# A change to a kernel

A Trainium2 kernel in Tile. Each change is traced through the code before it is run; then its result is given, and at the end why.

## The inputs

From the reference program:

~~~python
D_MODEL = 1024
BATCH = 1
SEQ = 1024
DEPTH = 1
D_MIX = D_MODEL
GROUP_WIDTH = D_MIX // 4
POOL_WINDOWS = (2, 4, 8, 16)
POOL_GROUP = GROUP_WIDTH // len(POOL_WINDOWS)
SCONV_K = 3
SSD_D_INNER = GROUP_WIDTH
SSD_HEAD_DIM = 64
SSD_HEADS = SSD_D_INNER // SSD_HEAD_DIM
SSD_GROUPS = 2
SSD_STATE = 128
SSD_CONV_K = 4
SSD_CHUNK = 128
SSD_CONV_DIM = SSD_D_INNER + 2 * SSD_GROUPS * SSD_STATE
S5_WIDTH = GROUP_WIDTH
S5_GROUP = 16
S5_GROUPS = S5_WIDTH // S5_GROUP
S5_STATE = 64
MLP_HIDDEN = 4 * D_MODEL
EPS = 1e-6
IN_SPLITS = (GROUP_WIDTH,
             GROUP_WIDTH, GROUP_WIDTH, GROUP_WIDTH,
             SSD_D_INNER, SSD_CONV_DIM, SSD_HEADS,
             S5_WIDTH)
D_IN_PROJ = sum(IN_SPLITS)
IN_SPLIT_IDX = tuple(int(v) for v in np.cumsum(IN_SPLITS)[:-1])
kernel_name = "hymba_style_pool_conv_ssd_s5_hybrid"
f32 = jnp.float32
_first_inputs = setup_inputs
_narrow_inputs = setup_inputs
~~~

The reference program's inputs, by name, type and shape:

~~~text
x: float32 [1, 1024, 1024]
c: float32 [1, 1024]
norm_mix_w: float32 [1, 1024]
norm_mlp_w: float32 [1, 1024]
ada_w: float32 [1, 1024, 6144]
ada_b: float32 [1, 6144]
w_in: float32 [1, 1024, 2308]
pool_w: float32 [1, 4, 64, 64]
pool_scale: float32 [1, 256]
sconv_w: float32 [1, 3, 256]
ssd_conv_w: float32 [1, 4, 768]
ssd_conv_b: float32 [1, 768]
ssd_dt_bias: float32 [1, 4]
ssd_a_log: float32 [1, 4]
ssd_d: float32 [1, 4]
s5_a_re: float32 [1, 16, 64]
s5_a_im: float32 [1, 16, 64]
s5_log_step: float32 [1, 16]
s5_b_re: float32 [1, 16, 64, 16]
s5_b_im: float32 [1, 16, 64, 16]
s5_c_re: float32 [1, 16, 16, 64]
s5_c_im: float32 [1, 16, 16, 64]
s5_d: float32 [1, 256]
s5_glu_w: float32 [1, 256, 256]
s5_glu_b: float32 [1, 256]
branch_norm_w: float32 [1, 1024]
w_out: float32 [1, 1024, 1024]
mlp_w1: float32 [1, 1024, 4096]
mlp_w2: float32 [1, 4096, 1024]
final_norm_w: float32 [1024]
~~~

## The kernel

This version passes the check below. Parts that the changes do not touch are left out, as marked.

~~~python
import math
from contextlib import ExitStack
import numpy as np
import concourse.bass as bass
import concourse.tile as tile
from concourse import mybir
from concourse._compat import with_exitstack
F32 = mybir.dt.float32
F32R = mybir.dt.float32r
BF16 = mybir.dt.bfloat16
I32 = mybir.dt.int32
AF = mybir.ActivationFunctionType
ALU = mybir.AluOpType
ADD, SUB, MUL = ALU.add, ALU.subtract, ALU.mult
D = 1024
S = 1024
NB = 8
P = 128
EPS = 1e-6
MAGIC = 12582912.0
LOG2E = 1.4426950408889634
LN2_HI = 0.693145751953125
LN2_LO = math.log(2.0) - LN2_HI
TWO_PI = 2.0 * math.pi
PI_1 = 6.28125
PI_2 = 0.001934051513671875
PI_3 = TWO_PI - PI_1 - PI_2
# ... lines 28 to 38 stand in the diff
for _k, _w in _PK:
    _OFF[_k] = (_n, _w)
# ... lines 41 to 47 stand in the diff
    const = ctx.enter_context(tc.tile_pool(name="const", bufs=1))
    sm = ctx.enter_context(tc.tile_pool(name="sm", bufs=1))
    gp = ctx.enter_context(tc.tile_pool(name="gp", bufs=1))
    wp = ctx.enter_context(tc.tile_pool(name="wp", bufs=1))
    pp = ctx.enter_context(tc.tile_pool(name="pp", bufs=4, space=bass.MemoryType.PSUM))
    dr = ctx.enter_context(tc.tile_pool(name="dr", bufs=1, space=bass.MemoryType.DRAM))
    def gran(name, dt=F32, tag="m"):
        return gp.tile([P, 1024], dt, tag=tag, name=name, bufs=BUFS[tag])
    def half(name, dt=F32, tag="s"):
        return gp.tile([P, 512], dt, tag=tag, name=name, bufs=BUFS[tag])
    def bank(name, tag="ms"):
        return pp.tile([P, 512], F32, tag=tag, name=name)
    def small(name, w):
        return sm.tile([P, w], F32, tag=name, name=name)
    def f(t):
        return t.bitcast(F32)
    def tap(name, ap):
        if dbg is not None and name in dbg:
            SY.dma_start(out=dbg[name], in_=ap)
    H = (slice(0, 512), slice(512, 1024))
    pkt = const.tile([P, NPK], F32, tag="pkt", name="pkt")
    def pv(name, lo=0, hi=None):
        o, w = _OFF[name]
# ... lines 71 to 77 stand in the diff
    xt = [gran(f"x{tb}", tag="x") for tb in range(NB)]
    def load_x(tbs):
        for tb in tbs:
            SY.dma_start(out=xt[tb], in_=x[tb * P:(tb + 1) * P, :])
    load_x(range(4))
    def load_w(src, name):
        t = wp.tile([P, 1024], F32, tag="ws", name=f"ws_{name}", bufs=2)
        SY.dma_start(out=t, in_=src)
        return t
    def split_w(t, name):
        hi = wp.tile([P, 1024], F32R, tag="wh", name=f"wh_{name}", bufs=4)
        lo = wp.tile([P, 1024], F32R, tag="wl", name=f"wl_{name}", bufs=4)
        with tc.high_priority():
# ... lines 91 to 156 stand in the diff
        (eng or V).tensor_tensor(out=o, in0=a, in1=b, op=op)
        return o
    def tsc(a, s1, op0, s2=None, op1=None, o=None):
        if o is None:
            o = tmp(a.shape[1])
        if op1 is None:
            V.tensor_scalar(out=o, in0=a, scalar1=s1, scalar2=None, op0=op0)
# ... lines 164 to 166 left out
    def stt(a, s, b, op0, op1, o=None):
        if o is None:
            o = tmp(a.shape[1])
        V.scalar_tensor_tensor(out=o, in0=a, scalar=s, in1=b, op0=op0, op1=op1)
        return o
    def exp_parts(z):
        n = z.shape[1]
        zc = tsc(z, -87.0, ALU.max, 88.0, ALU.min)
        kf = tsc(zc, LOG2E, MUL, MAGIC, ADD)
        kf = tsc(kf, MAGIC, SUB, o=kf)
# ... lines 177 to 179 left out
        for q in (720.0, 120.0, 24.0, 6.0, 2.0, 1.0):
            stt(p, 1.0 / q, r, ADD, MUL, o=p)
        _cnt[0] += 1
        ki = sm.tile([P, n], I32, tag=f"ti{_cnt[0]}", name=f"ti{_cnt[0]}")
        V.tensor_scalar(out=ki, in0=kf, scalar1=127.0, scalar2=8388608.0, op0=ADD, op1=MUL)
        tk = ki.bitcast(F32)
        return tk, tt(p, tk, MUL)
# ... lines 187 to 193 stand in the diff
        step = ex[:, 0:8]
        R["aexp"] = small("aexp", 4)
        V.tensor_copy(out=R["aexp"], in_=ex[:, 8:12])
        are, aim = pv("are"), pv("aim")
        z = tt(are, step, MUL)
        tk, pt = exp_parts(z)
        mag = tt(tk, pt, ADD)
        mm1 = stt(tk, -1.0, pt, ADD, ADD)
        th = tt(aim, step, MUL)
        kf = tsc(th, 1.0 / TWO_PI, MUL, MAGIC, ADD)
        kf = tsc(kf, MAGIC, SUB, o=kf)
        r = stt(kf, -PI_1, th, MUL, ADD)
# ... lines 206 to 227 left out
        V.reciprocal(out=rden, in_=den)
# ... lines 229 to 236 left out
        V.tensor_copy(out=Lr[:, 8:16], in_=lre)
        V.tensor_copy(out=Li[:, 8:16], in_=lim)
# ... lines 239 to 257 left out
        for _ in range(3):
# ... lines 259 to 271 left out
        def powers(c1, s1, top, nm):
            c_, s_ = small(f"{nm}c", 8 * top), small(f"{nm}s", 8 * top)
            c3, s3 = (t.rearrange("p (q c) -> p q c", q=8) for t in (c_, s_))
            ta, tb = tmp(4 * top), tmp(4 * top)
            V.memset(c3[:, :, 0:1], 1.0)
            V.memset(s3[:, :, 0:1], 0.0)
            V.tensor_copy(out=c3[:, :, 1:2], in_=c1.unsqueeze(2))
            V.tensor_copy(out=s3[:, :, 1:2], in_=s1.unsqueeze(2))
            n = 2
            while n < top:
# ... lines 282 to 284 left out
                a3, b3 = (t[:, 0:8 * w].rearrange("p (q c) -> p q c", q=8) for t in (ta, tb))
                bc = lambda t: t[:, :, n:n + 1].to_broadcast([P, 8, w])
                x0, y0 = c3[:, :, 1:n], s3[:, :, 1:n]
                tt(x0, bc(c3), MUL, o=a3)
                tt(y0, bc(s3), MUL, o=b3)
                tt(a3, b3, SUB, o=c3[:, :, n + 1:2 * n])
                tt(x0, bc(s3), MUL, o=a3)
# ... lines 292 to 295 left out
        def square(c_, s_, co, so):
            stt(s_, 2.0, c_, MUL, MUL, o=so)
            stt(s_, -2.0, s_, MUL, MUL, o=co)
            tsc(co, 1.0, ADD, o=co)
            unit(co, so)
        R["elo"] = powers(c1, s1, 16, "elo")
        c16, s16 = tmp(8), tmp(8)
# ... lines 303 to 308 stand in the diff
    for b in range(2):
        G.dma_start(out=kpad[b][:, :, 0:112], in_=zt[0:32, 0:448].rearrange("p (q t) -> p q t", q=4))
    def s5_large(b):
        (Lr, Li), (fre, fim) = prm["L"], prm["f"]
        q0 = 4 * b
        ar, bd = half(f"s5ar{b}"), half(f"s5bd{b}")
        bbr, bbi, t1, t2, ncim = (ar[:, i * 64:(i + 1) * 64] for i in range(5))
        bdr, bdi = bd[:, 0:128], bd[:, 128:256]
        pq = lambda name: pv(name, q0 * 16, q0 * 16 + 64)
        r3 = lambda t: t.rearrange("p (q h) -> p q h", q=4)
        bq = lambda a: a[:, q0:q0 + 4].unsqueeze(2).to_broadcast([P, 4, 16])
        V.tensor_scalar(out=ncim, in0=pq("cim"), scalar1=-1.0, scalar2=None, op0=MUL)
        V.memset(bd[:, 0:256], 0.0)
        for o, x1, y1, x2, y2, op in ((bbr, fre, "bre", fim, "bim", SUB), (bbi, fre, "bim", fim, "bre", ADD)):
# ... lines 323 to 325 left out
        for o, src in ((bdr, bbr), (bdi, bbi)):
            o4 = o.rearrange("p (q g h) -> p q g h", q=4, g=2)
            for g2 in range(2):
                s_ = slice(64 * g2, 64 * g2 + 64)
                V.tensor_copy(out=o4[s_, :, g2, :], in_=r3(src)[s_])
        Lb = lambda t, lo: (t[:, lo * 8:lo * 8 + 64].rearrange("p (m q) -> p q m", m=8)[:, q0:q0 + 4, :]
                            .unsqueeze(3).to_broadcast([P, 4, 8, 16]))
        Bb = lambda a: r3(a).unsqueeze(2).to_broadcast([P, 4, 8, 16])
# ... lines 334 to 336 left out
        for nm, p1, p2, op in (("r", Lr, Li, SUB), ("i", Li, Lr, ADD)):
# ... lines 338 to 349 left out
        tt(Bb(ncim), Lb(Li, 1), MUL, o=g4(gb_))
        tt(ga, gb_, ADD, o=CPr)
        tt(Bb(ncim), Lb(Lr, 1), MUL, o=g4(ga))
        tt(Bb(pq("cre")), Lb(Li, 1), MUL, o=g4(gb_))
        tt(ga, gb_, SUB, o=CPi)
        kal = half(f"kal{b}")
        ps = bank(f"kps{b}")
# ... lines 357 to 364 left out
        A.copy(out=kal[0:32, :], in_=ps[0:32, :])
        k3 = kal.rearrange("p (q t) -> p q t", q=4)
        V.tensor_tensor(out=k3[0:32, :, 0:16], in0=k3[0:32, :, 0:16], in1=r3(pq("dmat"))[0:32], op=ADD)
        T = []
        SY.dma_start(out=kpad[b][:, :, 112:240], in_=k3[0:32])
        kp = kpad[b]
        for g2 in range(2):
            t = half(f"toep{g2}{b}", tag="t")
            src = bass.AP(tensor=kp.tensor, offset=kp[g2 * 16:g2 * 16 + 16].offset,
# ... lines 374 to 377 left out
        lo = [t[:, q0:q0 + 4, :].unsqueeze(2).to_broadcast([P, 4, 8, 16]) for t in prm["elo"]]
        hi = [t[:, q0:q0 + 4, :].unsqueeze(3).to_broadcast([P, 4, 8, 16]) for t in prm["ehi"]]
        tt(lo[0], hi[0], MUL, o=g4(ga))
        tt(lo[1], hi[1], MUL, o=g4(gb_))
        tt(ga, gb_, SUB, o=ct)
        tt(lo[0], hi[1], MUL, o=g4(ga))
        tt(lo[1], hi[0], MUL, o=g4(gb_))
        tt(ga, gb_, ADD, o=st)
        return WT, (CPr, CPi), T, (ct, st)
    def s5_half(b, tables, Vb, GT):
# ... lines 388 to 405 left out
        tt(pr, ct, MUL, o=t1)
        tt(pi, st, MUL, o=t2)
        tt(t1, t2, ADD, o=Zr)
        tt(pi, ct, MUL, o=t1)
        tt(pr, st, MUL, o=t2)
        tt(t1, t2, SUB, o=Zi)
# ... lines 412 to 418 left out
        for xx, a, c_, op in ((X[0], ct, st, SUB), (X[1], st, ct, ADD)):
# ... lines 420 to 422 left out
            last = V.tensor_tensor(out=q3(xx)[:, :, 1:128], in0=q3(t1)[:, :, 0:127], in1=q3(t2)[:, :, 0:127], op=op)
# ... lines 424 to 426 left out
        for g2 in range(2):
            ps = bank(f"s5y{b}{g2}")
            s_ = slice(64 * g2, 64 * g2 + 64)
# ... lines 430 to 443 left out
        for h in range(2):
            ps = bank(f"s5gp{b}{h}")
            for i4 in range(4):
                i = h * 4 + i4
                PE.transpose(ps[:, i4 * P:(i4 + 1) * P], Gs[:, i * P:(i + 1) * P], ident)
            A.copy(out=gt3[:, h * 4:(h + 1) * 4, :], in_=ps.rearrange("p (i c) -> p i c", i=4))
        return last
    def s5_glu(GT):
        ys = []
        hb = small("hglub", 2)
        glw = half("glw")
        SY.dma_start(out=glw, in_=w_gl)
        A.mul(out=hb, in_=pv("glub"), mul=0.5)
        for h in range(2):
            for mb in range(2):
                ps = bank(f"glu{mb}{h}")
                for k in range(2):
                    PE.matmul(ps, glw[:, k * 256 + mb * P:k * 256 + (mb + 1) * P], GT[k][:, H[h]],
                              start=(k == 0), stop=(k == 1))
                th = half(f"ydt{mb}{h}")
                A.activation(out=th, in_=ps, func=AF.Tanh, scale=0.25, bias=hb[:, mb:mb + 1])
                ys.append(th)
        for h in range(2):
            for mb in range(2):
                g = GT[mb][:, H[h]]
                V.scalar_tensor_tensor(out=g, in0=ys[2 * h + mb], scalar=1.0, in1=g, op0=ADD, op1=MUL)
        return [[t[:, H[h]] for h in range(2)] for t in GT]
    def proj_mm(ps, hi, lo, ub, lb, ks, halves, first, last):
# ... lines 472 to 478 stand in the diff
        del between[:n]
    def proj(m, nm):
        hi, lo = split_w(load_w(w_in[m], nm), nm)
        ps = [bank(f"pj{nm}{h}", "pj") for h in range(2)]
# ... lines 483 to 517 stand in the diff
            V.tensor_tensor(out=t, in0=f(uh[k]), in1=f(ul[k]), op=ADD)
            SY.dma_start(out=dbg["uT"][k], in_=t)
    cvwh, cvbh = small("cvwh", 24), small("cvbh", 6)
# ... lines 521 to 541 stand in the diff
    dts = small("dts", 32)
    dtd = dr.tile([S, 4], F32, tag="dtd", name="dtd")
    uh8 = [t.rearrange("p (c j) -> p j c", j=8) for t in uh]
    ul8 = [t.rearrange("p (c j) -> p j c", j=8) for t in ul]
    for j in range(8):
        ps = bank(f"s5p{j}", "pj")
        o = ps[:, 0:NS]
        for k in range(NB):
            wh, wl = (t[:, (k % 3) * NS:(k % 3 + 1) * NS] for t in s5w[k // 3])
            PE.matmul(o, uh8[k][:, j], wh, start=(k == 0), stop=False)
            PE.matmul(o, uh8[k][:, j], wl, start=False, stop=False)
            PE.matmul(o, ul8[k][:, j], wh, start=False, stop=(k == NB - 1))
        m = 7 - j
        for b in range(2):
            v4 = Vt[b].rearrange("p (g m h) -> p g m h", g=8, m=8)
            A.copy(out=v4[:, :, m, :], in_=ps[:, b * P:(b + 1) * P].rearrange("p (g h) -> p g h", g=8))
        A.copy(out=dts[:, j * 4:(j + 1) * 4], in_=ps[:, 256:260])
    G.dma_start(out=dtd.rearrange("(c j) h -> c (j h)", j=8), in_=dts)
    dtr = small("dtr", 32)
# ... lines 561 to 567 stand in the diff
    tt(r8(dtr), hb8(pv("dtb")), ADD, o=r8(dtx))
    nab = stt(dtx, -1.0, dtx, MUL, ALU.min)
    tk, pt = exp_parts(nab)
    ex = tt(tk, pt, ADD)
    sden = tsc(ex, 2.0, ADD)
    V.reciprocal(out=sden, in_=sden)
    sv = tt(ex, sden, MUL)
# ... lines 575 to 580 left out
    dt = stt(p_, 2.0, rl, MUL, ADD, small("dt", 32))
    adt = tmp(32)
    V.scalar_tensor_tensor(out=r8(adt), in0=r8(dt), scalar=-1.0, in1=hb8(prm["aexp"]), op0=MUL, op1=MUL)
    ah = sm.tile([P, 32], F32R, tag="adth", name="adth")
    al = sm.tile([P, 32], F32R, tag="adtl", name="adtl")
    V.tensor_copy(out=ah, in_=adt)
    V.tensor_tensor(out=al, in0=adt, in1=f(ah), op=SUB)
# ... lines 588 to 590 left out
    ngb = const.tile([P, P], BF16, tag="ngb", name="ngb")
    A.activation(out=mgr, in_=pv("mle"), func=AF.Copy, scale=-1.0, bias=1.0)
    A.copy(out=oner, in_=one)
    onr = oner.to_broadcast([P, P])
    A.activation(out=mgb, in_=pv("mle"), func=AF.Copy, scale=-1.0, bias=1.0)
    A.activation(out=ngb, in_=ident, func=AF.Copy, scale=NEG)
    last = s5_half(0, tables, Vt[0], GT[0])
# ... lines 598 to 606 stand in the diff
    for t2_ in range(4):
        ps = bank(f"zp{t2_}", "pj")
        for e in range(2):
            o = ps[:, e * 256:(e + 1) * 256]
            ts_ = slice((2 * t2_ + e) * P, (2 * t2_ + e + 1) * P)
            for k in range(NB):
                wh, wl = (t[:, (k % 4) * 256:(k % 4 + 1) * 256] for t in zw[k // 4])
                PE.matmul(o, uh[k][:, ts_], wh, start=(k == 0), stop=False)
                PE.matmul(o, uh[k][:, ts_], wl, start=False, stop=False)
                PE.matmul(o, ul[k][:, ts_], wh, start=False, stop=(k == NB - 1))
        t = sz[t2_ // 2][:, H[t2_ % 2]]
        A.activation(out=t, in_=ps, func=AF.Tanh, scale=0.5)
        V.scalar_tensor_tensor(out=t, in0=t, scalar=1.0, in1=ps, op0=ADD, op1=MUL)
    def row_of(s_, nm):
        col = small(f"{nm}c", 8)
        tt(mod[:, s_ * 8:s_ * 8 + 8], pv("ada_b", s_ * 8, s_ * 8 + 8), ADD, o=col)
        row = gran(nm, tag="g5")
        for h in range(2):
            ps = bank(f"{nm}{h}")
            for j in range(4):
                PE.matmul(ps[:, j * P:(j + 1) * P], col[:, h * 4 + j:h * 4 + j + 1].to_broadcast([P, P]), ident,
                          start=True, stop=True)
            A.copy(out=row[:, H[h]], in_=ps)
        return row
    g1row = row_of(2, "g1row")
    ps = bank("sfx")
    for o, l_ in ((ps[:, 0:32], mgr), (ps[:, 32:64], onr)):
        PE.matmul(o, l_, ah, start=True, stop=False)
        PE.matmul(o, l_, al, start=False, stop=True)
    sfx = small("sfxe", 64)
    A.activation(out=sfx, in_=ps[:, 0:64], func=AF.Exp)
    cdec = sfx[:, 32:64]
    dtdte = tt(dt, sfx[:, 0:32], MUL, small("dtdte", 32))
    yc = xsT
    carry = small("carry", 256)
    h4 = lambda t: t.rearrange("p (g h l) -> p g h l", g=2, h=2)
    h64 = lambda t: t.rearrange("p (h e) -> p h e", h=4)
    for q in range(8):
        cs = slice(q * P, (q + 1) * P)
        qh = slice(q * 4, (q + 1) * 4)
        b64 = lambda t: t[:, qh].unsqueeze(2).to_broadcast([P, 4, 64])
        mb = pv("mle").unsqueeze(1).to_broadcast([P, 4, P])
# ... lines 649 to 656 stand in the diff
        PE.matmul(psd, mgr, R_[1], start=False, stop=False)
        PE.matmul(psd, ngb, mgb.unsqueeze(1).to_broadcast([P, 4, P]), start=False, stop=True)
        dec, E = half(f"dec{q}"), half(f"E{q}")
        A.activation(out=dec, in_=psd, func=AF.Exp)
        for g in range(2):
            PE.matmul(pss[:, g * P:(g + 1) * P], BT[g][:, cs], CT[g][:, cs], start=True, stop=True)
            PE.transpose(pst[:, g * P:(g + 1) * P], xsT[g][:, cs], ident)
            PE.transpose(pst[:, 256 + g * P:256 + (g + 1) * P], BT[g][:, cs], ident)
        tt(h4(dec), pss[:, 0:256].rearrange("p (g l) -> p g l", g=2).unsqueeze(2).to_broadcast([P, 2, 2, P]), MUL,
           o=h4(dec))
        xx, btk = half(f"xx{q}"), half(f"btk{q}")
# ... lines 668 to 671 left out
        tt(h64(pst[:, 0:256]), pv("ssdr").unsqueeze(2).to_broadcast([P, 4, 64]), MUL, o=h64(yv))
        if q < 7:
            A.copy(out=btk, in_=pst[:, 256:512])
        if q > 0:
# ... lines 676 to 678 left out
            for g in range(2):
                e2 = E[:, g * 256:(g + 1) * 256].rearrange("p (h l) -> p h l", h=2)
                tt(e2, CT[g][:, cs].unsqueeze(1).to_broadcast([P, 2, P]), MUL, o=e2)
        psy = bank(f"sy{q}")
        for hd in range(4):
# ... lines 684 to 687 left out
        if q < 7:
# ... lines 689 to 691 left out
            if q == 0:
                A.copy(out=carry, in_=pss[:, 256:512])
# ... lines 694 to 698 left out
        ss = stat(f"ssc{q}")
        A.activation(out=xdt, in_=yv, func=AF.Square, accum_out=ss)
        r = rstd_of(ss, 1.0 / 256, 4.0 * EPS, f"rsc{q}")
        V.tensor_scalar(out=yv, in0=yv, scalar1=r, scalar2=None, op0=MUL)
        for g in range(2):
            PE.transpose(psy[:, 256 + g * P:256 + (g + 1) * P], yv[:, g * P:(g + 1) * P], ident)
            A.copy(out=yc[g][:, cs], in_=psy[:, 256 + g * P:256 + (g + 1) * P])
    def norm_of(grp, y, eps, tag):
        ps = bank(f"bss{grp}", "pj")
        sq = [gran(f"sq{grp}{b}", tag=tag) for b in range(2)]
        for h in range(2):
            for b in range(2):
                A.activation(out=sq[b][:, H[h]], in_=y[b][h], func=AF.Square)
            tt(sq[0][:, H[h]], sq[1][:, H[h]], ADD, o=sq[0][:, H[h]])
        for tb in range(NB):
            PE.matmul(ps[:, tb:tb + 1], sq[0][:, tb * P:(tb + 1) * P], one, start=True, stop=True)
        r = small(f"br{grp}", 8)
        V.tensor_scalar(out=r, in0=ps[:, 0:8], scalar1=1.0 / 256, scalar2=eps, op0=MUL, op1=ADD)
# ... lines 717 to 727 stand in the diff
        def slide(o, i_, n, lo, hi):
            A.copy(out=o[lo:hi, 0:n], in_=i_[lo:hi, 0:n])
            tt(i_[lo:hi, n:], i_[lo:hi, :S - n], ADD, o=o[lo:hi, n:])
        if b == 0:
            slide(w_, v, 1, 0, 64)
            slide(t, v, 1, 64, 128)
            slide(w_, t, 2, 64, 128)
        else:
# ... lines 736 to 739 left out
            A.copy(out=w_[0:64, :], in_=t[0:64, :])
        tt(w_[:, 0:16], pv("corr", b * 16, b * 16 + 16), MUL, o=w_[:, 0:16])
        V.scalar_tensor_tensor(out=w_, in0=w_, scalar=pv("winv", b, b + 1), in1=v, op0=MUL, op1=SUB)
        return w_
    def pool_mix(b, w_):
        y = [half(f"ya{b}{h}", tag="t") for h in range(2)]
        for h in range(2):
            ps = bank(f"pm{b}{h}", "pj")
            PE.matmul(ps, plw[:, b * P:(b + 1) * P], w_[:, H[h]], start=True, stop=True)
            A.activation(out=y[h], in_=ps, func=AF.Copy, scale=pv("psc", b, b + 1))
        ya.append(y)
    yb = []
    def gated(b):
        qv, cv = gran(f"gq{b}"), gran(f"gv{b}")
        for h in range(2):
            A.copy(out=qv[:, H[h]], in_=gc[b][h])
        ps = proj(6 + b, f"gh{b}")
        for h in range(2):
            tt(qv[:, H[h]], ps[h], MUL, o=qv[:, H[h]])
        A.activation(out=cv, in_=qv, func=AF.Copy, scale=pv("scw", b * 3 + 2, b * 3 + 3))
        for j in range(2):
            d_ = 2 - j
            V.scalar_tensor_tensor(out=cv[:, d_:], in0=qv[:, :S - d_], scalar=pv("scw", b * 3 + j, b * 3 + j + 1),
                                   in1=cv[:, d_:], op0=MUL, op1=ADD)
        return cv
    pw0 = pool_window(0)
# ... lines 766 to 782 stand in the diff
        yb.append(y)
    if stop <= 3:
        for n_, t_ in (("ya", ya), ("yb", yb), ("yc", yc), ("yd", yd)):
            for i in range(2):
                for h in range(2):
                    if dbg is not None:
                        SY.dma_start(out=dbg[f"{n_}{i}"][:, H[h]], in_=t_[i][:, H[h]] if n_ == "yc" else t_[i][h])
        return
    def prepare(grp, y, last=False):
        yh, yl = [], []
        for b in range(2):
            if last:
                hi, lo = ([half(f"y{n_}{grp}{b}{h}", F32R, t_) for h in range(2)] for n_, t_ in ("hs", "lt"))
            else:
                hi, lo = (gran(f"y{n_}{grp}{b}", F32R, "u") for n_ in "hl")
                hi, lo = ([t[:, H[h]] for h in range(2)] for t in (hi, lo))
            for h in range(2):
                A.copy(out=hi[h], in_=y[b][h])
                V.tensor_tensor(out=lo[h], in0=y[b][h], in1=f(hi[h]), op=SUB)
            yh.append(hi)
            yl.append(lo)
# ... lines 804 to 811 left out
    def project(prep, r, after_tb=None):
        grp, yh, yl, wo = prep
        for tb in range(NB):
            ts_ = slice((tb % 4) * P, (tb % 4 + 1) * P)
            for h in range(2):
# ... lines 817 to 825 left out
                else:
                    V.scalar_tensor_tensor(out=hh, in0=ps, scalar=r[:, tb:tb + 1], in1=hh, op0=MUL, op1=ADD)
            if after_tb is not None:
                after_tb(tb)
    pd, rd = prepare(3, yd), norm_of(3, yd, 16.0 * EPS, "u")
    ht = []
    for tb in range(NB):
        t = gran(f"h{tb}", tag="u")
        SY.dma_start(out=t, in_=x[tb * P:(tb + 1) * P, :])
        ht.append(t)
    pa, ra = prepare(0, ya), norm_of(0, ya, EPS, "m")
# ... lines 837 to 839 left out
    project(pa, ra, lambda tb: rb.append(norm_of(1, yb, EPS, "m")) if tb == 3 else None)
    pc = prepare(2, [[t[:, H[h]] for h in range(2)] for t in yc], True)
    project(pb, rb[0])
    vh = [gran(f"vh{k}", F32R, "u") for k in range(NB)]
    vl = [gran(f"vl{k}", F32R, "x") for k in range(NB)]
    nv = [None] * NB
    for j in range(NB):
        modulation(3, 4, j, amul2, ash2, "nw2")
    def to_v(tb):
        nv[tb] = gran(f"nv{tb}", tag="g5" if tb % 4 < 2 else "m")
        r = normalise(ht[tb], nv[tb], f"v{tb}")
# ... lines 851 to 867 stand in the diff
            for k in range(NB):
                proj_mm(ps, hi, lo, vh[k], vl[k], slice(k * P, (k + 1) * P), (h,), k == 0, k == NB - 1)
            r = gran(f"r{m}{h}")[:, 0:512]
            A.activation(out=r, in_=ps[h], func=AF.Relu)
            tt(r, r, MUL, o=r)
            a, b = half(f"sh{m}{h}", F32R, "s"), half(f"sl{m}{h}", F32R, "t")
            A.copy(out=a, in_=r)
            V.tensor_tensor(out=b, in0=r, in1=f(a), op=SUB)
            shi.append(a)
            slo.append(b)
        return shi, slo
    def down(nb, acts):
        ws = []
        for i in range(KB):
            m = nb * KB + i
            t = load_w(w2[m], f"w2{m}")
            tt(t, g2row, MUL, o=t)
            ws.append(split_w(t, f"w2{m}"))
        for tb in range(NB):
            ts_ = slice((tb % 4) * P, (tb % 4 + 1) * P)
            for h in range(2):
                ps = bank(f"m2{nb}{tb}{h}")
                for i in range(KB):
                    (shi, slo), (whi, wlo) = acts[i], ws[i]
                    shi, slo = shi[tb // 4][:, ts_], slo[tb // 4][:, ts_]
                    PE.matmul(ps, shi, whi[:, H[h]], start=(i == 0), stop=False)
                    PE.matmul(ps, shi, wlo[:, H[h]], start=False, stop=False)
                    PE.matmul(ps, slo, whi[:, H[h]], start=False, stop=(i == KB - 1))
                tt(ht[tb][:, H[h]], ps, ADD, o=ht[tb][:, H[h]])
            if nb == NH - 1:
                finish(tb)
    fin = {}
    def finish(tb):
        if not fin:
            fin["w"] = gran("fw", tag="x")
            SY.dma_start(out=fin["w"], in_=fnw.broadcast_to([P, D]))
        o = gran(f"o{tb}")
        r = normalise(ht[tb], o, f"f{tb}")
        V.scalar_tensor_tensor(out=o, in0=ht[tb], scalar=r, in1=fin["w"], op0=MUL, op1=MUL)
# ... lines 907 to 913 stand in the diff
    down(*pend)
def pack(i):
    g = {k: np.asarray(v) for k, v in i.items()}
    z = np.float32
    col = lambda a: np.ascontiguousarray(a.reshape(-1, P).T)
    t = {}
    r = np.arange(P)
    t["ident"] = np.eye(P, dtype=z)
    t["mle"] = (r[:, None] <= r[None, :]).astype(z)
    win = np.repeat(np.array([2, 4, 8, 16], z), 64)
    t["winv"] = col((1.0 / win).astype(z))
    cnt = np.minimum(np.arange(1, 17, dtype=z)[None, :], win[:, None])
    t["corr"] = (win[:, None] / cnt).astype(z).reshape(2, P, 16).transpose(1, 0, 2).reshape(P, 32)
    t["nw"], t["nw2"], t["ada_b"] = col(g["norm_mix_w"][0]), col(g["norm_mlp_w"][0]), col(g["ada_b"][0])
    t["scw"] = g["sconv_w"][0].T.reshape(2, P, 3).transpose(1, 0, 2).reshape(P, 6)
    t["cvw"] = g["ssd_conv_w"][0].T.reshape(6, P, 4).transpose(1, 0, 2).reshape(P, 24)
    t["cvb"] = col(g["ssd_conv_b"][0])
    order = np.arange(256).reshape(2, 4, 2, 16).transpose(0, 2, 1, 3).reshape(256)
    rows = np.concatenate([np.arange(768), 768 + order])
    t["bw"] = col(g["branch_norm_w"][0][rows])
    t["psc"], t["glub"] = col(g["pool_scale"][0]), col(g["s5_glu_b"][0][order])
# ... lines 935 to 937 left out
    gq = lambda a: a.reshape(8, 2, 64, -1).transpose(1, 2, 0, 3).reshape(P, -1)
    t["are"], t["aim"] = gq(g["s5_a_re"][0]), gq(g["s5_a_im"][0])
    t["lst"] = gq(np.repeat(g["s5_log_step"][0][:, None], 64, 1))
    t["bre"], t["bim"] = gq(g["s5_b_re"][0]), gq(g["s5_b_im"][0])
    t["cre"], t["cim"] = gq(g["s5_c_re"][0].transpose(0, 2, 1)), gq(g["s5_c_im"][0].transpose(0, 2, 1))
    dm = np.zeros((P, 8, 16), z)
    d = g["s5_d"][0].reshape(8, 2, 16)
# ... lines 945 to 947 left out
    t["dmat"] = dm.reshape(P, 128)
    pw = np.zeros((P, 2, P), z)
    for b in range(2):
        for e in range(2):
            pw[e * 64:(e + 1) * 64, b, e * 64:(e + 1) * 64] = g["pool_w"][0][2 * b + e]
    wg = g["s5_glu_w"][0][order][:, order].reshape(2, P, 256).transpose(1, 0, 2).reshape(P, 512)
    wi = g["w_in"][0].reshape(8, P, -1).transpose(1, 0, 2)
    pk = np.concatenate([np.asarray(t[k], z).reshape(P, w) for k, w in _PK], axis=1)
    ada = np.ascontiguousarray(g["ada_w"][0].T).reshape(48, P, D)
    sd = np.concatenate([wi[:, :, 2052:2308], wi[:, :, 2048:2052]], axis=2)
    ws = np.zeros((3, P, 1024), z)
    for k in range(8):
        ws[k // 3, :, (k % 3) * 260:(k % 3 + 1) * 260] = sd[:, k]
    wz = wi[:, :, 1024:1280].reshape(P, 2, 1024).transpose(1, 0, 2)
# ... lines 962 to 968 stand in the diff
    import concourse.bacc as _bacc
    import concourse.tile as _tile
    from concourse import mybir as _mybir
    from concourse.bass_utils import run_bass_kernel_spmd as _run
    nc = _bacc.Bacc("TRN2", target_bir_lowering=False, num_devices=1)
    arrays, args = {}, []
    for name, a in pack(inputs).items():
        a = np.ascontiguousarray(a)
        arrays[f"in_{name}_dram"] = a
        args.append(nc.dram_tensor(f"in_{name}_dram", a.shape, _mybir.dt.from_np(a.dtype), kind="ExternalInput").ap())
    o = nc.dram_tensor("out_0_dram", (S, D), F32, kind="ExternalOutput").ap()
    args.append(o)
    with _tile.TileContext(nc, schedule_with_timeline_sim=True) as tc:
        body(tc, *args)
    r = _run(nc, [arrays], core_ids=[0])
    return r.results[0]["out_0_dram"].reshape(1, S, D)
~~~

## The check

Each version is built for the chip and then run in the instruction-level simulator with its race detector on. The run must end, and the outputs must be finite and agree with the reference within bounds. A version can fail by a data race, a semaphore race, a deadlock, NaN or inf, wrong values, a read of memory that it has not written, or a refusal by the build. The simulator fills memory that was never written with NaN and refuses most reads of bytes that still belong to an earlier tile. Tile gives a tile its slot at its first write; tiles of one tag take their slots in the order in which the code first writes them, while other ready work may be reordered; a deadlock over slots is found when the kernel is built.

## Change 1, to the kernel above

~~~diff
--- before.py
+++ after.py
@@ -28,11 +28,11 @@
 NEG = -1.0e30
 BUFS = {"u": 16, "x": 8, "m": 4, "g5": 3, "s": 8, "t": 8}
 _PK = [
-    ("ident", 128), ("mle", 128), ("winv", 2), ("corr", 32),
+    ("ident", 128), ("winv", 2), ("corr", 32),
     ("nw", 8), ("nw2", 8), ("ada_b", 48), ("bw", 8),
     ("scw", 6), ("cvw", 24), ("cvb", 6), ("psc", 2), ("glub", 2),
     ("dtb", 4), ("ssdr", 4), ("are", 8), ("aim", 8), ("lst", 8), ("alog", 4),
-    ("bre", 128), ("bim", 128), ("cre", 128), ("cim", 128), ("dmat", 128),
+    ("mle", 128), ("bre", 128), ("bim", 128), ("cre", 128), ("cim", 128), ("dmat", 128),
 ]
 _OFF = {}
 _n = 0
@@ -41,7 +41,7 @@
     _n += _w
 NPK = _n
 @with_exitstack
-def body(ctx: ExitStack, tc: tile.TileContext, x, c, pk, adaT, w_s5, w_z, w_pl, w_gl, w_in, w_out, w1, w2, fnw, out,
+def body(ctx: ExitStack, tc: tile.TileContext, x, c, pk, adaT, w_x, w_s5, w_z, w_pl, w_gl, w_in, w_out, w1, w2, fnw, out,
          dbg=None, stop=99):
     nc = tc.nc
     V, A, PE, G, SY = nc.vector, nc.scalar, nc.tensor, nc.gpsimd, nc.sync
@@ -71,7 +71,8 @@
         return pkt[:, o + lo:o + (w if hi is None else hi)]
     c_row = gran("c_row", tag="u")
     SY.dma_start(out=c_row[0:1, :], in_=c)
-    SY.dma_start(out=pkt, in_=pk)
+    first = _OFF["mle"][0]
+    SY.dma_start(out=pkt[:, 0:first], in_=pk[:, 0:first])
     ident = pv("ident")
     one = const.tile([P, 1], F32, tag="one", name="one")
     G.memset(one, 1.0)
@@ -91,66 +92,18 @@
             A.copy(out=hi, in_=t)
             V.tensor_tensor(out=lo, in0=t, in1=f(hi), op=SUB)
         return hi, lo
-    cond = gran("cond")
-    for h in range(2):
-        ps = bank(f"cb{h}", "pj")
-        PE.matmul(ps, one[0:1, :].to_broadcast([1, P]), c_row[0:1, H[h]], start=True, stop=True)
-        A.activation(out=cond[:, H[h]], in_=ps, func=AF.Tanh, scale=0.5)
-        V.scalar_tensor_tensor(out=cond[:, H[h]], in0=cond[:, H[h]], scalar=1.0, in1=ps, op0=ADD, op1=MUL)
-    mod = small("mod", 48)
-    def ada_load(s, j, tag="m"):
-        t = gran(f"ada{s}_{j}", tag=tag)
-        SY.dma_start(out=t, in_=adaT[s * 8 + j])
-        return t
-    def ada_block(s, j, t):
-        col = mod[:, s * 8 + j:s * 8 + j + 1]
-        V.scalar_tensor_tensor(out=t, in0=t, scalar=0.5, in1=cond, op0=MUL, op1=MUL, accum_out=col)
-    amul = small("amul", 8)
-    ash = small("ash", 8)
-    amul2 = small("amul2", 8)
-    ash2 = small("ash2", 8)
-    adab1 = small("adab1", 48)
-    V.tensor_scalar(out=adab1, in0=pv("ada_b"), scalar1=1.0, scalar2=None, op0=ADD)
-    def modulation(s_sh, s_sc, j, mulcol, shcol, wname):
-        i, k = s_sc * 8 + j, s_sh * 8 + j
-        V.scalar_tensor_tensor(out=mulcol[:, j:j + 1], in0=mod[:, i:i + 1], scalar=adab1[:, i:i + 1],
-                               in1=pv(wname, j, j + 1), op0=ADD, op1=MUL)
-        V.tensor_tensor(out=shcol[:, j:j + 1], in0=mod[:, k:k + 1], in1=pv("ada_b", k, k + 1), op=ADD)
-    mhalf = small("mhalf", 1)
-    V.memset(mhalf, -0.5)
-    def rstd_of(ss, scale, eps, name):
-        n = ss.shape[1]
-        r = stat(name, n)
-        G.tensor_scalar(out=r, in0=ss, scalar1=scale, scalar2=eps, op0=MUL, op1=ADD)
-        G.tensor_tensor(out=r, in0=r, in1=mhalf.to_broadcast([P, n]), op=ALU.pow)
-        return r
-    def stat(nm, w=1):
-        return sm.tile([P, w], F32, tag="stat", name=nm, bufs=8)
-    def normalise(t, junk, nm):
-        ss = stat(f"ss_{nm}")
-        A.activation(out=junk, in_=t, func=AF.Square, accum_out=ss)
-        return rstd_of(ss, 1.0 / D, EPS, f"rs_{nm}")
-    def modulated_T(n, k, h, mulcol, shcol, hi, lo, nm, act):
-        ps = bank(f"tp_{nm}{k}{h}")
-        for t4 in range(4):
-            PE.transpose(ps[:, t4 * P:(t4 + 1) * P], n[h * 4 + t4][:, k * P:(k + 1) * P], ident)
-        m, b = mulcol[:, k:k + 1], shcol[:, k:k + 1]
-        A.activation(out=hi[:, H[h]], in_=ps, func=AF.Identity, scale=m, bias=b)
-        t = half(f"t32_{nm}{k}{h}")
-        if act:
-            A.activation(out=t, in_=ps, func=AF.Identity, scale=m, bias=b)
-        else:
-            V.tensor_scalar(out=t, in0=ps, scalar1=m, scalar2=b, op0=MUL, op1=ADD)
-        V.tensor_tensor(out=lo[:, H[h]], in0=t, in1=f(hi[:, H[h]]), op=SUB)
     _cnt = [0]
     arena = {}
-    def new_arena(name, w):
-        arena["t"], arena["o"] = gran(name, tag="g5") if w > 512 else half(name), 0
+    def new_arena(name):
+        arena["t"], arena["o"] = [half(f"{name}{i}") for i in range(2)], 0
+        for t in arena["t"]:
+            V.memset(t[:, 0:1], 0.0)
     def tmp(w):
         o = arena["o"]
+        if o // 512 != (o + w - 1) // 512:
+            o = 512
         arena["o"] = o + w
-        assert arena["o"] <= arena["t"].shape[1]
-        return arena["t"][:, o:o + w]
+        return arena["t"][o // 512][:, o % 512:o % 512 + w]
     def tt(a, b, op, o=None, eng=None):
         if o is None:
             o = tmp(a.shape[1])
@@ -187,7 +140,7 @@
     prm = {}
     def s5_small():
         R = prm
-        new_arena("s5ar", 1024)
+        new_arena("s5ar")
         o = _OFF["lst"][0]
         tk, pt = exp_parts(pkt[:, o:o + 12])
         ex = tt(tk, pt, ADD)
@@ -303,6 +256,59 @@
         square(R["elo"][0][:, :, 8], R["elo"][1][:, :, 8], c16, s16)
         R["ehi"] = powers(c16, s16, 8, "ehi")
         R.update(L=(Lr, Li), f=(fre, fim))
+    s5_small()
+    cond = gran("cond")
+    for h in range(2):
+        ps = bank(f"cb{h}", "pj")
+        PE.matmul(ps, one[0:1, :].to_broadcast([1, P]), c_row[0:1, H[h]], start=True, stop=True)
+        A.activation(out=cond[:, H[h]], in_=ps, func=AF.Tanh, scale=0.5)
+        V.scalar_tensor_tensor(out=cond[:, H[h]], in0=cond[:, H[h]], scalar=1.0, in1=ps, op0=ADD, op1=MUL)
+    mod = small("mod", 48)
+    lastload = [None]
+    def ada_load(s, j, tag="m"):
+        t = gran(f"ada{s}_{j}", tag=tag)
+        lastload[0] = SY.dma_start(out=t, in_=adaT[s * 8 + j])
+        return t
+    def ada_block(s, j, t):
+        col = mod[:, s * 8 + j:s * 8 + j + 1]
+        V.scalar_tensor_tensor(out=t, in0=t, scalar=0.5, in1=cond, op0=MUL, op1=MUL, accum_out=col)
+    amul = small("amul", 8)
+    ash = small("ash", 8)
+    amul2 = small("amul2", 8)
+    ash2 = small("ash2", 8)
+    adab1 = small("adab1", 48)
+    V.tensor_scalar(out=adab1, in0=pv("ada_b"), scalar1=1.0, scalar2=None, op0=ADD)
+    def modulation(s_sh, s_sc, j, mulcol, shcol, wname):
+        i, k = s_sc * 8 + j, s_sh * 8 + j
+        V.scalar_tensor_tensor(out=mulcol[:, j:j + 1], in0=mod[:, i:i + 1], scalar=adab1[:, i:i + 1],
+                               in1=pv(wname, j, j + 1), op0=ADD, op1=MUL)
+        V.tensor_tensor(out=shcol[:, j:j + 1], in0=mod[:, k:k + 1], in1=pv("ada_b", k, k + 1), op=ADD)
+    mhalf = small("mhalf", 1)
+    V.memset(mhalf, -0.5)
+    def rstd_of(ss, scale, eps, name):
+        n = ss.shape[1]
+        r = stat(name, n)
+        G.tensor_scalar(out=r, in0=ss, scalar1=scale, scalar2=eps, op0=MUL, op1=ADD)
+        G.tensor_tensor(out=r, in0=r, in1=mhalf.to_broadcast([P, n]), op=ALU.pow)
+        return r
+    def stat(nm, w=1):
+        return sm.tile([P, w], F32, tag="stat", name=nm, bufs=8)
+    def normalise(t, junk, nm):
+        ss = stat(f"ss_{nm}")
+        A.activation(out=junk, in_=t, func=AF.Square, accum_out=ss)
+        return rstd_of(ss, 1.0 / D, EPS, f"rs_{nm}")
+    def modulated_T(n, k, h, mulcol, shcol, hi, lo, nm, act):
+        ps = bank(f"tp_{nm}{k}{h}")
+        for t4 in range(4):
+            PE.transpose(ps[:, t4 * P:(t4 + 1) * P], n[h * 4 + t4][:, k * P:(k + 1) * P], ident)
+        m, b = mulcol[:, k:k + 1], shcol[:, k:k + 1]
+        A.activation(out=hi[:, H[h]], in_=ps, func=AF.Identity, scale=m, bias=b)
+        t = half(f"t32_{nm}{k}{h}")
+        if act:
+            A.activation(out=t, in_=ps, func=AF.Identity, scale=m, bias=b)
+        else:
+            V.tensor_scalar(out=t, in0=ps, scalar1=m, scalar2=b, op0=MUL, op1=ADD)
+        return V.tensor_tensor(out=lo[:, H[h]], in0=t, in1=f(hi[:, H[h]]), op=SUB)
     kpad = [dr.tile([32, 4, 240], F32, tag=f"kpad{b}", name=f"kpad{b}") for b in range(2)]
     zt = half("zt")
     G.memset(zt, 0.0)
@@ -472,7 +478,7 @@
         for w_, u_, a, b in ((hi, ub, True, False), (hi, lb, False, False), (lo, ub, False, True)):
             for h in halves:
                 PE.matmul(ps[h], w_[:, ks], u_[:, H[h]], start=(a and first), stop=(b and last))
-    between = [(s_, j) for s_ in (4, 3, 5) for j in range(NB)]
+    between = [(s_, j) for s_ in (3, 5) for j in range(NB)]
     def ada_some(n):
         for s_, j in between[:n]:
             ada_block(s_, j, load_w(adaT[s_ * 8 + j], f"ada{s_}_{j}"))
@@ -483,35 +489,77 @@
         for k in range(NB):
             proj_mm(ps, hi, lo, uh[k], ul[k], slice(k * P, (k + 1) * P), (0, 1), k == 0, k == NB - 1)
         return ps
-    NF = 3
-    ada_tag = ("g5", "m")
+    NX = 6
+    XAT = 8
     def ready(tbs):
         for tb in tbs:
-            r = normalise(xt[tb], gran(f"j_u{tb}", tag="u"), f"u{tb}")
+            r = normalise(xt[tb], gran(f"j_u{tb}", tag="u" if tb < 4 else "g5"), f"u{tb}")
             V.tensor_scalar(out=xt[tb], in0=xt[tb], scalar1=r, scalar2=None, op0=MUL)
-    ada = {(0, e): ada_load(e, 0, ada_tag[e]) for e in (1, 0)}
-    first = [load_w(w_in[10], "x0")]
-    load_x(range(4, NB))
+    xw = []
+    def load_xw(k):
+        t = wp.tile([P, 1024], F32, tag="ws", name=f"ws_x{k}", bufs=2)
+        SY.dma_start(out=t[:, 0:768], in_=w_x[k])
+        return t
+    def split_xw(k, t):
+        if k % 2 == 0:
+            xw.append([(wp.tile([P, 1024], F32R, tag=f"w{n_}", name=f"w{n_}_x{k}", bufs=4), half(f"w{n_}_y{k}", F32R, "t"))
+                       for n_ in "hl"])
+        (h4, h2), (l4, l2) = xw[-1]
+        e = k % 2
+        for hi, lo, a, w in ((h4, l4, 0, 512), (h2, l2, 512, 256)):
+            hi, lo, src = hi[:, e * w:(e + 1) * w], lo[:, e * w:(e + 1) * w], t[:, a:a + w]
+            A.copy(out=hi, in_=src)
+            V.tensor_tensor(out=lo, in0=src, in1=f(hi), op=SUB)
+    def xw_of(k, i):
+        (h4, h2), (l4, l2) = xw[k // 2]
+        o = (k % 2) * (512 if i < 4 else 256) + (i % 4) * P
+        return (h4, l4, o) if i < 4 else (h2, l2, o)
+    ada_tag = ("m", "g5")
+    uh = [gran(f"uh{k}", F32R, "u") for k in range(NB)] if False else []
+    ul = []
     ready(range(4))
-    uh, ul = [], []
-    fps = [[bank(f"pjx{i}{h}", "pj" if i < 2 else "ms") for h in range(2)] for i in range(NF)]
-    for k in range(NB):
-        for e in (1, 0):
-            ada_block(e, k, ada[k, e] if k == 0 else ada_load(e, k, ada_tag[e]))
-        modulation(0, 1, k, amul, ash, "nw")
-        uh.append(gran(f"uh{k}", F32R, "u"))
-        ul.append(gran(f"ul{k}", F32R, "u"))
-        for h in range(2):
-            if k == 0:
-                if h == 0:
-                    first[0] = split_w(first[0], "x0")
-                else:
-                    ready(range(4, NB))
+    xb = []
+    for h in range(2):
+        if h == 0:
+            ps = [bank(f"pjx{i}{h}", "pj" if i < 4 else "ms") for i in range(NX)]
+        for k in range(NB):
+            if h == 0:
+                t = load_xw(k)
+                ab = [ada_load(e, k, ada_tag[e]) for e in (1, 0)]
+                if k == XAT:
+                    with tc.issue_after(lastload[0].ins):
+                        load_x(range(4, NB))
+                split_xw(k, t)
+                for e in (1, 0):
+                    ada_block(e, k, ab[1 - e])
+                modulation(0, 1, k, amul, ash, "nw")
+                uh.append(gran(f"uh{k}", F32R, "u"))
+                ul.append(gran(f"ul{k}", F32R, "u"))
+            elif k == 0:
+                with tc.issue_after(lastload[0].ins):
+                    if XAT >= NB:
+                        load_x(range(4, NB))
+                    SY.dma_start(out=pkt[:, first:], in_=pk[:, first:])
+                    plw = small("plw", 256)
+                    SY.dma_start(out=plw, in_=w_pl)
+                ready(range(4, NB))
             modulated_T(xt, k, h, amul, ash, uh[k], ul[k], "u", True)
-        if k == 0:
-            first += [split_w(load_w(w_in[10 + i], f"x{i}"), f"x{i}") for i in range(1, NF)]
-        for i in range(NF):
-            proj_mm(fps[i], *first[i], uh[k], ul[k], slice(k * P, (k + 1) * P), (0, 1), k == 0, k == NB - 1)
+            if h == 1 and k == 0:
+                for i in range(NX):
+                    xb.append(gran(f"xb{i}", tag="x" if i < 4 else "m"))
+                    A.copy(out=xb[i][:, H[0]], in_=ps[i])
+                ps = [bank(f"pjx{i}{h}", "pj" if i < 4 else "ms") for i in range(NX)]
+            if h == 1:
+                for e in (2, 4):
+                    ada_block(e, k, ada_load(e, k, "g5"))
+            for i in range(NX):
+                wh, wl, o = xw_of(k, i)
+                c_ = slice(o, o + P)
+                PE.matmul(ps[i], wh[:, c_], uh[k][:, H[h]], start=(k == 0), stop=False)
+                PE.matmul(ps[i], wh[:, c_], ul[k][:, H[h]], start=False, stop=False)
+                PE.matmul(ps[i], wl[:, c_], uh[k][:, H[h]], start=False, stop=(k == NB - 1))
+    for i in range(NX):
+        A.copy(out=xb[i][:, H[1]], in_=ps[i])
     if dbg is not None and "uT" in dbg:
         for k in range(8):
             t = gran(f"dbgu{k}")
@@ -521,21 +569,19 @@
     V.tensor_scalar(out=cvwh, in0=pv("cvw"), scalar1=0.5, scalar2=None, op0=MUL)
     V.tensor_scalar(out=cvbh, in0=pv("cvb"), scalar1=0.5, scalar2=None, op0=MUL)
     def conv_silu(i):
-        ps = fps[i] if i < NF else proj(10 + i, f"x{i}")
-        xb, cv, th = gran(f"xb{i}"), gran(f"cv{i}"), gran(f"xa{i}", tag="x")
-        for h in range(2):
-            A.copy(out=xb[:, H[h]], in_=ps[h])
-            A.activation(out=cv[:, H[h]], in_=ps[h], func=AF.Identity, scale=cvwh[:, i * 4 + 3:i * 4 + 4],
-                         bias=cvbh[:, i:i + 1])
+        cv, x_ = gran(f"cv{i}"), xb[i]
+        o = x_ if i < 4 else gran(f"xa{i}", tag="x")
+        A.activation(out=cv, in_=x_, func=AF.Identity, scale=cvwh[:, i * 4 + 3:i * 4 + 4], bias=cvbh[:, i:i + 1])
         for j in range(3):
             d_ = 3 - j
-            V.scalar_tensor_tensor(out=cv[:, d_:], in0=xb[:, :S - d_], scalar=cvwh[:, i * 4 + j:i * 4 + j + 1],
+            V.scalar_tensor_tensor(out=cv[:, d_:], in0=x_[:, :S - d_], scalar=cvwh[:, i * 4 + j:i * 4 + j + 1],
                                    in1=cv[:, d_:], op0=MUL, op1=ADD)
-        A.activation(out=th, in_=cv, func=AF.Tanh)
-        V.scalar_tensor_tensor(out=th, in0=th, scalar=1.0, in1=cv, op0=ADD, op1=MUL)
-        return th
-    xact = [conv_silu(i) for i in range(NF)]
-    s5_small()
+        A.activation(out=o, in_=cv, func=AF.Tanh)
+        V.scalar_tensor_tensor(out=o, in0=o, scalar=1.0, in1=cv, op0=ADD, op1=MUL)
+        return o
+    xact = [None] * NX
+    for i in (4, 5):
+        xact[i] = conv_silu(i)
     NS = 260
     s5w = [split_w(load_w(w_s5[i], f"s5{i}"), f"s5{i}") for i in range(3)]
     Vt = [gran(f"s5v{i}", tag="g5") for i in range(2)]
@@ -561,7 +607,7 @@
     G.dma_start(out=dtr.rearrange("p (q h) -> p q h", q=8), in_=dtd.rearrange("(q l) h -> l q h", q=8))
     GT = Vt
     tables = s5_large(0)
-    arena["o"] = 0
+    new_arena("dtar")
     r8 = lambda t: t.rearrange("p (q h) -> p q h", q=8)
     hb8 = lambda t: t.unsqueeze(1).to_broadcast([P, 8, 4])
     dtx = tmp(32)
@@ -598,9 +644,8 @@
     with tc.issue_after(last.ins):
         s5_half(1, s5_large(1), Vt[1], GT[1])
     yd = s5_glu(GT)
-    for j in range(NB):
-        ada_block(2, j, ada_load(2, j, "x"))
-    xact += [conv_silu(i) for i in range(NF, 6)]
+    for i in range(4):
+        xact[i] = conv_silu(i)
     xsT, BT, CT = xact[0:2], xact[2:4], xact[4:6]
     zw = [split_w(load_w(w_z[i], f"z{i}"), f"z{i}") for i in range(2)]
     sz = [gran(f"sz{i}", tag="x") for i in range(2)]
@@ -649,8 +694,9 @@
         R_ = []
         for src, nm in ((ah, "Rh"), (al, "Rl")):
             o = half(f"{nm}{q}", F32R)
-            V.tensor_tensor(out=o.rearrange("p (h l) -> p h l", h=4), in0=mb,
-                            in1=f(src)[:, qh].unsqueeze(2).to_broadcast([P, 4, P]), op=MUL)
+            for hd in range(4):
+                A.activation(out=o[:, hd * P:(hd + 1) * P], in_=pv("mle"), func=AF.Copy,
+                             scale=f(src)[:, q * 4 + hd:q * 4 + hd + 1])
             R_.append(o)
         psd, pse, pss, pst = (bank(f"sd{n_}{q}") for n_ in "dest")
         PE.matmul(psd, mgr, R_[0], start=True, stop=False)
@@ -717,11 +763,8 @@
         G.tensor_tensor(out=r, in0=r, in1=mhalf.to_broadcast([P, 8]), op=ALU.pow)
         return r
     ya = []
-    plw = small("plw", 256)
-    SY.dma_start(out=plw, in_=w_pl)
     def pool_window(b):
         ps = proj(b, f"pl{b}")
-        ada_some(2)
         v, w_, t = gran(f"pv{b}"), gran(f"pw{b}"), gran(f"pt{b}")
         for h in range(2):
             A.copy(out=v[:, H[h]], in_=ps[h])
@@ -766,17 +809,12 @@
     pw1 = pool_window(1)
     pool_mix(0, pw0)
     gc = [proj(4, "gc0")]
-    ada_some(2)
     pool_mix(1, pw1)
     cvs = [gated(0)]
-    ada_some(2)
     gc.append(proj(5, "gc1"))
-    ada_some(2)
     cvs.append(gated(1))
-    ada_some(2)
     for b in range(2):
         ps = proj(2 + b, f"gb{b}")
-        ada_some(2)
         y = [half(f"yb{b}{h}", tag="t") for h in range(2)]
         for h in range(2):
             tt(cvs[b][:, H[h]], ps[h], MUL, o=y[h])
@@ -851,17 +889,21 @@
         V.tensor_scalar(out=nv[tb], in0=ht[tb], scalar1=r, scalar2=None, op0=MUL)
         if tb % 4 == 3:
             for k in range(NB):
-                modulated_T(nv, k, tb // 4, amul2, ash2, vh[k], vl[k], "v", k % 2)
+                nv.append(modulated_T(nv, k, tb // 4, amul2, ash2, vh[k], vl[k], "v", k % 2))
     project(pc, None, to_v)
     if stop <= 4:
         for tb in range(NB):
             SY.dma_start(out=out[tb * P:(tb + 1) * P, :], in_=ht[tb])
         return
-    g2row = row_of(5, "g2row")
     KB = 2
     NH = 32 // KB
     def hidden(m):
         hi, lo = split_w(load_w(w1[m], f"w1{m}"), f"w1{m}")
+        if between and m > 0:
+            with tc.issue_after(nv[-1].ins):
+                for s_, j in between[:4]:
+                    ada_block(s_, j, ada_load(s_, j, "g5"))
+                del between[:4]
         ps = [bank(f"m1{m}{h}", "pj") for h in range(2)]
         shi, slo = [], []
         for h in range(2):
@@ -907,7 +949,11 @@
         SY.dma_start(out=out[tb * P:(tb + 1) * P, :], in_=o)
     pend = None
     for nb in range(NH):
-        acts = [hidden(nb * KB + i) for i in range(KB)]
+        acts = []
+        for i in range(KB):
+            acts.append(hidden(nb * KB + i))
+            if nb * KB + i == 2:
+                g2row = row_of(5, "g2row")
         if pend is not None:
             down(*pend)
         pend = (nb, acts)
@@ -962,7 +1008,7 @@
     blk = lambda a: np.ascontiguousarray(a.reshape(8, P, -1, P).transpose(2, 1, 0, 3)).reshape(-1, P, 1024)
     return {
         "x": g["x"].reshape(S, D), "c": g["c"].reshape(1, D), "pk": np.ascontiguousarray(pk), "ada": ada,
-        "w_s5": ws, "w_z": wz, "w_pl": pw.reshape(P, 256), "w_gl": wg, "w_in": blk(g["w_in"][0][:, :2048]), "w_out": g["w_out"][0][rows].reshape(8, P, D),
+        "w_x": g["w_in"][0][:, 1280:2048].reshape(8, P, 768), "w_s5": ws, "w_z": wz, "w_pl": pw.reshape(P, 256), "w_gl": wg, "w_in": blk(g["w_in"][0][:, :1024]), "w_out": g["w_out"][0][rows].reshape(8, P, D),
         "w1": blk(g["mlp_w1"][0]), "w2": g["mlp_w2"][0].reshape(32, P, 1024), "fnw": g["final_norm_w"].reshape(1, D),
     }
 def kernel(**inputs):
~~~

### Trace

1. Hunks in order.
   - `_PK`: "mle" moves behind "alog"; NPK keeps its size.
   - Signature and `pack`: new `w_x`, and `w_in` cut to 1024 columns.
   - `pkt` load split at `first = _OFF["mle"][0]`.
   - `s5_small` moves ahead of `cond`. Its arena becomes two "s" halves and `tmp` loses its assert.
   - `between` loses s=4.
   - Front projection rewritten: NX=6, column halves h=0 and 1, weights in tags wh, wl and t, accumulators in pj and ms, `xb` in x and m.
   - `conv_silu` reads `xb`. Its order is 4, 5, then 0..3.
   - A `dtar` arena replaces `arena["o"] = 0`.
   - The s=2 modulation loads move forward, joined by s=4.
   - SSD `R_` is built on ScalarE.
   - `plw` loads earlier, and the printed `ada_some` calls go.
   - `modulated_T` returns its last instruction; s=5 blocks move into `hidden`; `g2row` comes after m=2.

2. Is any pkt column read before its DMA? Columns below `first` hold ident through alog. `exp_parts(pkt[:, o:o + 12])` takes lst (8) and alog (4), which are still adjacent. The other printed early reads are are, aim, ada_b, nw and ident, all in the first part. mle, bre, bim, cre, cim and dmat are read in `s5_large`, the mgr setup and the SSD, traced after `SY.dma_start(out=pkt[:, first:], ...)`. Closed for printed lines.

3. Do arguments and weights match? The dict order x, c, pk, ada, w_x, w_s5 matches the signature. Columns 1280:2048 are the conv block: 4*256 for the first four splits plus 256 for z. Old block 10+i starts at 1280+128i. `w_x[k]` is [128, 768], written to `t[:, 0:768]`, and only 0:512 and 512:768 are read. Remaining `proj` indices are 0..7, and 1024 columns give exactly eight blocks.

4. Weight packing. At k=0, h4 gets 0:512 and h2 gets 0:256. At k=1 the upper halves are filled. `xw_of(1,5)` gives o = 256+128 = 384, so it reads 384:512 of h2, source columns 640:768, which is block 5. `xw_of(7,3)` gives 512+384 = 896:1024. Four pairs use 4 wh, 4 wl and 8 t slots, exactly the bufs, with no other printed t tile first written before h=1 ends. ws rotates over two slots, each freed by its split.

5. PSUM: pj and ms have four banks each. h=0 holds pjx0..3 in pj and pjx4..5 in ms, leaving two for `tp_u`. At h=1, k=0 the transpose takes one of the two free ms banks, `A.copy(out=xb[i][:, H[0]], in_=ps[i])` drains six, then six new tiles open. The drains come before the new tiles' first writes, so nothing waits on a later tile. Each group has its own bank, start at k=0 and stop at k=7 on the third matmul. The Trainium skill's PSUM page says first_mm clears the whole bank's bits; with one group per bank, none is hurt.

6. Tag x, eight slots: x0..x7 fill it. xb0..3 are first written after the k=0, h=1 transpose, and need x0..x3, last read by k=7, h=0. That is earlier, so free. xa4 and xa5 take slots of x4..x7, done after h=1, k=7. Then 6 are held, and sz0, sz1 make 8. The removed `ada_load(2, j, "x")` no longer needs one. Any x tile in the omitted `s5_half` lines cannot be counted.

7. Tag m, four slots: cond plus rotating ada0_k; then cond, xb4, xb5, cv4 is 4; cv5 follows xb4's release. Does cond now living to `hidden(2)` starve `to_v`? cond, nv2, nv3 is 3, nv6 makes 4, and nv7 takes a slot freed by the transposes at tb=3. `hidden` r tiles rotate over three. It closes.

8. Tag u, sixteen: c_row and j_u0..3 end before uh7 and ul7 need slots. j_u4..7 would have met 16 live tiles there; `"u" if tb < 4 else "g5"` sends them to g5. In g5 ada1_k ends first, then the j_u tiles, then ada2 and ada4; the order agrees. Later Vt takes two and g1row the third.

9. DMA order: XAT=8, so `k == XAT` never fires and `if XAT >= NB` loads x4..x7 at h=1, before `ready(range(4, NB))`. `lastload[0]` is ada0_7 by then. The edges point back to an earlier SY instruction, and nothing its load needs depends on the loads held behind it, so they make no cycle.

10. Arena. Does `tmp` corrupt? At o=504, w=16 it moves to 512, tile 1. Near 1024 a crossing would wrap onto 512, and o=1024 would index tile 2. The old assert bounded the total at 1024, and the single crossing at 512 costs less than one width. Visible widths are 8 and 12, then 64+64 (elo), 8+8, 32+32 (ehi). The total depends on omitted lines and cannot be formed, so a possible overflow remains unproven. `dtar` uses 32-wide pieces, which divide 512. Old temporaries stay in their own tiles until their last access. The two memsets are followed by writes before reads.

11. Conv: in place for i<4, the three shifted reads of `x_` all precede `A.activation(out=o, in_=cv, func=AF.Tanh)`, which has a write-after-read dependency. Same taps and bias as before. `xact` is complete before it is unpacked.

12. SSD `R_`: each activation writes mle times `f(src)[:, q*4+hd]` into 128 columns, for q=7, hd=3 column 31 of 32. Copy with a pointer scale already serves `psc`. The Trainium skill's ScalarE page allows a [128,1] pointer scale. The values equal the old broadcast product; the F32R output feeds PE.

13. Modulation blocks: removed `ada_some` calls number 2 (pool_window, twice)+4+2 (gb, twice), that is 4+8+4 = 16 blocks. The old list had 24, all needed before g2row, so omitted lines consume at least 8. With s=3 first in the new list, those cover s=3; s=5 remains for m=1 and m=2, four each, before `row_of(5)`. Whether all eight precede `modulation(3, 4, ...)` depends on omitted lines near `prepare`; four prepare calls are consistent. s=4 and s=2 are summed in the h=1 loop.

14. `nv.append` leaves indices 0..7 intact, and `nv[-1]` is a VectorE instruction. g2row is assigned after hidden(2), and the first `down` follows hidden(3). ada5 tiles in g5 follow nv4 and nv5, which the transposes free.

15. Space: bufs and tag widths are unchanged, and the g5 arena moved into existing s slots. `dtar` adds two s tiles while s5 tables live; their tags are partly omitted.

16. Weighing: no printed line fails. The riskiest new access is the xb0..3 write into x slots, closed by x0..x3's last read at k=7 of h=0. Residual risks are the arena wrap and slots in omitted s5 lines. The forecast is a pass.

Verdict before the run: it passes the check (chance of passing: 76 in 100).

### Result

The version passed the check.

## Why change 1 passed

A near version deadlocked:

~~~text
DeadlockException: Deadlock detected!
Tile wh_s50_1049 (needed by I-1051, InstTensorCopy from kernel.py::92) is waiting for a slot of tag 'wh' of pool 'wp' (bufs=4); all of that tag's slots are held by wh_x0_374, wh_x2_464, wh_x4_554, wh_x6_644.
Tile ul7_700 (needed by I-709, InstTensorTensor from kernel.py::308) is waiting for a slot of tag 'u' of pool 'gp' (bufs=16); all of that tag's slots are held by s5ar_90, uh0_386, uh1_429, uh2_476, uh3_519, uh4_566, uh5_609, uh6_656, uh7_699, ul0_387, ul1_430, ul2_477, ul3_520, ul4_567, ul5_610, ul6_657.
[cut]
~~~

From that version to this one (the hunks that bear on the fault; 8 others are left out):

~~~diff
--- before.py
+++ after.py
@@ -95,11 +95,14 @@
     _cnt = [0]
     arena = {}
-    def new_arena(name, w):
-        arena["t"], arena["o"] = gran(name, tag="u") if w > 512 else half(name), 0
+    def new_arena(name):
+        arena["t"], arena["o"] = [half(f"{name}{i}") for i in range(2)], 0
+        for t in arena["t"]:
+            V.memset(t[:, 0:1], 0.0)
     def tmp(w):
         o = arena["o"]
+        if o // 512 != (o + w - 1) // 512:
+            o = 512
         arena["o"] = o + w
-        assert arena["o"] <= arena["t"].shape[1]
-        return arena["t"][:, o:o + w]
+        return arena["t"][o // 512][:, o % 512:o % 512 + w]
     def tt(a, b, op, o=None, eng=None):
         if o is None:
@@ -138,5 +141,5 @@
     def s5_small():
         R = prm
-        new_arena("s5ar", 1024)
+        new_arena("s5ar")
         o = _OFF["lst"][0]
         tk, pt = exp_parts(pkt[:, o:o + 12])
@@ -604,5 +608,5 @@
     GT = Vt
     tables = s5_large(0)
-    arena["o"] = 0
+    new_arena("dtar")
     r8 = lambda t: t.rearrange("p (q h) -> p q h", q=8)
     hb8 = lambda t: t.unsqueeze(1).to_broadcast([P, 8, 4])
~~~

The risky place is the arena's lifetime against tag "u" (16 slots). The near version used `gran(name, tag="u")` for "s5ar", opened before the front loop, and later reset it with `arena["o"] = 0`, so the dt temporaries reused the same tile. Its release therefore waited for work after `s5_large(0)`. The message lists s5ar, uh0 to uh7 and ul0 to ul6: 1 + 8 + 7 = 16, and ul7 is the seventeenth.

The cycle closes through the code. The h=0 matmuls of k=7 read `ul[7]`, and the h=1 matmuls, whose pj banks open only once the h=0 banks are drained, hold the wh_x tiles. "wh_s50" waits for those, the dt values wait for the w_s5 projection, and the arena waits for the dt values.

Here `new_arena("s5ar")` takes two "s" halves, so uh and ul fit exactly in 16. `new_arena("dtar")` opens fresh tiles, so the first pair no longer waits for the dt values. Either change plausibly breaks the cycle; each alone was not run. In the kernel before the change the arena sat in "g5" and `s5_small()` came after the front loop. The rule: a tile waits for a slot until all accessors of a holder are done, with first writes in code order.

On a chip. No chip run of this version is shown, and a pass in the simulator leaves that open.

The trace in hindsight. Step 8 comes nearest: it counts tag "u" and names "16 live tiles", the exact limit the near version exceeded, but it does not tie this to the arena. Step 10 notes that "Old temporaries stay in their own tiles until their last access", yet never asks what a reset kept across the front loop would hold. Step 15 sees the move to "s" but leaves the slots uncounted.

The pass settles the build's slot doubts in steps 6, 7, 14 and 15, and shows that the arena total of step 10 is acceptable to the check. Steps 6, 10, 13 and 15 rested partly on left-out lines; step 13's recount, 4 + 8 + 4 = 16 with 8 left, holds.

To carry over. When a scratch arena's first use moves ahead of a loop that fills a tag, count the arena among that tag's live tiles up to its last reuse, including reuse after an offset reset, and check whether that reuse depends on the loop.
